# A change to a kernel

A Trainium2 kernel in Tile. Each change is traced through the code before it is run; then its result is given, and at the end why.

## The inputs

From the reference program:

~~~python
D_MODEL = 1024
BATCH = 1
SEQ = 512
DEPTH = 1
ROPE_THETA = 500000.0
EPS = 1e-6
Q_BLOCK = 128
D_FF = 2816
MLA_HEADS = 8
MLA_Q_RANK = 256
MLA_KV_RANK = 128
MLA_NOPE = 64
MLA_ROPE = 32
MLA_V = 64
MLA_WIDTH = MLA_HEADS * MLA_V
DIFF_HEADS = 4
DIFF_HEAD_DIM = 64
DIFF_ROT = DIFF_HEAD_DIM // 4
DIFF_WIDTH = DIFF_HEADS * 2 * DIFF_HEAD_DIM
IN_SPLITS = (MLA_Q_RANK, MLA_KV_RANK, MLA_ROPE, DIFF_WIDTH, DIFF_WIDTH, DIFF_WIDTH, D_MODEL, D_MODEL)
IN_COLS = sum(IN_SPLITS)
kernel_name = "hybrid_mla_diffattn_gated_macaron"
_first_inputs = setup_inputs
_narrow_inputs = setup_inputs
~~~

The reference program's inputs, by name, type and shape:

~~~text
x: float32 [1, 512, 1024]
positions: int32 [1, 512]
ffn1_norm: float32 [1, 1024]
ffn1_w_gate: float32 [1, 1024, 2816]
ffn1_w_up: float32 [1, 1024, 2816]
ffn1_w_down: float32 [1, 2816, 1024]
mix_norm: float32 [1, 1024]
w_in: float32 [1, 1024, 4000]
mla_q_norm: float32 [1, 256]
mla_w_uq: float32 [1, 256, 768]
mla_kv_norm: float32 [1, 128]
mla_w_ukv: float32 [1, 128, 1024]
diff_lam_q1: float32 [1, 64]
diff_lam_k1: float32 [1, 64]
diff_lam_q2: float32 [1, 64]
diff_lam_k2: float32 [1, 64]
diff_subln: float32 [1, 128]
w_proj_mla: float32 [1, 512, 1024]
w_proj_diff: float32 [1, 512, 1024]
w_out: float32 [1, 1024, 1024]
ffn2_norm: float32 [1, 1024]
ffn2_w_gate: float32 [1, 1024, 2816]
ffn2_w_up: float32 [1, 1024, 2816]
ffn2_w_down: float32 [1, 2816, 1024]
final_norm: float32 [1024]
~~~

## The kernel

This version passes the check below.

~~~python
import math
from contextlib import ExitStack
import concourse.bass as bass
import concourse.tile as tile
from concourse import mybir
from concourse._compat import with_exitstack
F32 = mybir.dt.float32
F32R = mybir.dt.float32r
I32 = mybir.dt.int32
AF = mybir.ActivationFunctionType
ALU = mybir.AluOpType
AX = mybir.AxisListType
P = 128
T = 512
NB = T // P
DM = 1024
KT = DM // P
FF = 2816
FT = FF // P
EPS = 1e-6
NH = 8
NOPE = 64
ROPE = 32
VD = 64
DH = 4
HD = 64
ROT = 16
MLA_SCALE = (NOPE + ROPE) ** -0.5
DIFF_SCALE = HD ** -0.5
LAM_INIT = 0.8 - 0.6 * math.exp(-0.3 * 0)
TWO_PI = 2.0 * math.pi
C1 = 6.28125
C2 = TWO_PI - C1
PI_LO = 3.1415925
MAGIC = 12582912.0
RSQRT_MAGIC = float(0x5F3759DF)
BIG = 1e30
def as_f32(ap):
    return ap.bitcast(F32)
@with_exitstack
def hybrid_layer_kernel(ctx: ExitStack, tc: tile.TileContext, x, positions,
                        ffn1_norm, ffn1_w_gate, ffn1_w_up, ffn1_w_down, mix_norm, w_in,
                        mla_q_norm, mla_w_uq, mla_kv_norm, mla_w_ukv,
                        diff_lam_q1, diff_lam_k1, diff_lam_q2, diff_lam_k2, diff_subln,
                        w_proj_mla, w_proj_diff, w_out,
                        ffn2_norm, ffn2_w_gate, ffn2_w_up, ffn2_w_down, final_norm,
                        rope_const, out):
    nc = tc.nc
    vec, act, pool, pe = nc.vector, nc.scalar, nc.gpsimd, nc.tensor
    const = ctx.enter_context(tc.tile_pool(name="const", bufs=1))
    small = ctx.enter_context(tc.tile_pool(name="small", bufs=4))
    wraw = ctx.enter_context(tc.tile_pool(name="wraw", bufs=2))
    wspl = ctx.enter_context(tc.tile_pool(name="wspl", bufs=3))
    psum = ctx.enter_context(tc.tile_pool(name="psum", bufs=2, space=bass.MemoryType.PSUM))
    BANKS = dict(gb=3, sc=2, tp=2, pv=1)
    def bank(tag="gb"):
        return psum.tile([P, T], F32, name="bank_" + tag, tag=tag, bufs=BANKS[tag])
    ident = const.tile([P, P], F32, name="ident")
    pool.memset(ident, 1.0)
    pool.affine_select(out=ident, in_=ident, compare_op=ALU.is_equal, fill=0.0, base=0,
                       pattern=[[-1, P]], channel_multiplier=1)
    ones = const.tile([P, 1], F32, name="ones")
    pool.memset(ones, 1.0)
    cmask = const.tile([P, T], F32, name="cmask")
    pool.memset(cmask, 0.0)
    pool.affine_select(out=cmask[:, T - P:T], in_=cmask[:, T - P:T], compare_op=ALU.is_ge, fill=-BIG,
                       base=0, pattern=[[-1, P]], channel_multiplier=1)
    def load(view, eng=None):
        _, a, b = view.shape
        t = wraw.tile([P, a, b], F32, name="raw", tag="raw")
        (eng or nc.sync).dma_start(out=t, in_=view)
        return t
    def split(src, shape=None):
        shape = list(shape or src.shape)
        hi = wspl.tile(shape, F32R, name="whi", tag="whi")
        lo = wspl.tile(shape, F32R, name="wlo", tag="wlo")
        act.copy(hi, src)
        vec.tensor_tensor(out=lo, in0=src, in1=as_f32(hi), op=ALU.subtract)
        return hi, lo
    def kview(w, c0, c1):
        return w[0].rearrange("(a p) n -> p a n", p=P)[:, :, c0:c1]
    def mm3(ps, wh, wl, xh, xl, start, stop):
        pe.matmul(ps, wl, xh, start=start, stop=False)
        pe.matmul(ps, wh, xh, start=False, stop=False)
        pe.matmul(ps, wh, xl, start=False, stop=stop)
    def gemm(ps, whl, sel, xs):
        wh, wl = whl
        n = len(xs)
        for k, (xh, xl) in enumerate(xs):
            mm3(ps, sel(wh, k), sel(wl, k), xh, xl, k == 0, k == n - 1)
    def kcols(w, k):
        return w[:, k, :]
    GROWS = 28
    grow = const.tile([GROWS, P], F32, name="grow")
    r0 = 0
    gcol = {}
    for name, ap, n in (("ffn1", ffn1_norm, 8), ("mix", mix_norm, 8), ("ffn2", ffn2_norm, 8),
                        ("q", mla_q_norm, 2), ("kv", mla_kv_norm, 1), ("sub", diff_subln, 1)):
        act.dma_start(out=grow[r0:r0 + n, :], in_=ap.rearrange("o (a p) -> (o a) p", p=P))
        gcol[name] = r0
        r0 += n
    def rsqrt_cols(ssq, inv_n, n, name):
        v = small.tile([P, n], F32, name="rs_v")
        vec.tensor_scalar(out=v, in0=ssq, scalar1=inv_n, scalar2=EPS, op0=ALU.mult, op1=ALU.add)
        i = small.tile([P, n], I32, name="rs_i")
        vec.tensor_scalar(out=i, in0=v.bitcast(I32), scalar1=1, scalar2=None, op0=ALU.logical_shift_right)
        y = small.tile([P, n], F32, name=name, tag="rs_y")
        vec.tensor_scalar(out=y.bitcast(I32), in0=i, scalar1=-1.0, scalar2=RSQRT_MAGIC,
                          op0=ALU.mult, op1=ALU.add)
        h = small.tile([P, n], F32, name="rs_h")
        vec.tensor_scalar(out=h, in0=v, scalar1=-0.5, scalar2=None, op0=ALU.mult)
        for _ in range(3):
            t = small.tile([P, n], F32, name="rs_t")
            vec.tensor_tensor(out=t, in0=y, in1=y, op=ALU.mult)
            vec.tensor_tensor(out=t, in0=t, in1=h, op=ALU.mult)
            vec.scalar_tensor_tensor(out=y, in0=t, scalar=1.5, in1=y, op0=ALU.add, op1=ALU.mult)
        return y
    def bcast_cols(r):
        ps = bank("sc")
        for tb in range(NB):
            pe.matmul(ps[:, tb * P:(tb + 1) * P], r[:, tb:tb + 1].broadcast_to([P, P]), ident,
                      start=True, stop=True)
        return ps
    def ssq_cols(sq):
        ps = bank("sc")
        for tb in range(NB):
            pe.matmul(ps[:, tb:tb + 1], sq[:, tb * P:(tb + 1) * P], ones, start=True, stop=True)
        return ps[:, 0:NB]
    Rb = const.tile([P, T], F32, name="Rb")
    dram = ctx.enter_context(tc.tile_pool(name="dram", bufs=1, space=bass.MemoryType.DRAM))
    x1d = dram.tile([KT, P, T], F32, name="x1d")
    xg_stack = ExitStack()
    xgp = xg_stack.enter_context(tc.tile_pool(name="xgp", bufs=KT))
    ffn1_stack = ExitStack()
    xpool = ffn1_stack.enter_context(tc.tile_pool(name="xpool", bufs=1))
    work = ffn1_stack.enter_context(tc.tile_pool(name="work", bufs=2))
    xt = [xpool.tile([P, T], F32, name=f"xt{k}") for k in range(KT)]
    def gain_split(src, gain):
        xh = xgp.tile([P, T], F32R, name="xh", tag="xh")
        xl = xgp.tile([P, T], F32R, name="xl", tag="xl")
        act.activation(xh, src, AF.Copy, scale=gain)
        vec.scalar_tensor_tensor(out=xl, in0=src, scalar=gain, in1=as_f32(xh), op0=ALU.mult, op1=ALU.subtract)
        return xh, xl
    def set_R(r):
        ps = bcast_cols(r)
        vec.tensor_copy(Rb, ps)
    tbl = ExitStack()
    tcs = tbl.enter_context(tc.tile_pool(name="tcs", bufs=1, side="right"))
    tbl_a = ExitStack()
    tqk = tbl_a.enter_context(tc.tile_pool(name="tqk", bufs=1, side="right"))
    with tc.tile_pool(name="xnat", bufs=1) as xnp:
        gc = const.tile([P, GROWS], F32, name="gc")
        xn = xnp.tile([P, NB, DM], F32, name="xn")
        for c in range(4):
            cs = slice(c * 256, (c + 1) * 256)
            nc.sync.dma_start(out=xn[:, :, cs], in_=x[0].rearrange("(b p) d -> p b d", p=P)[:, :, cs])
        gps = bank("pv")
        pe.transpose(gps[:, 0:GROWS], grow, ident[0:GROWS, 0:GROWS])
        vec.tensor_copy(gc, gps[:, 0:GROWS])
        def gain(name, k):
            c = gcol[name] + k
            return gc[:, c:c + 1]
        xg = []
        for k in range(KT):
            ps = bank(("sc", "tp")[k % 2])
            for tb in range(NB):
                pe.transpose(ps[:, tb * P:(tb + 1) * P], xn[:, tb, k * P:(k + 1) * P], ident)
            xg.append(gain_split(ps, gain("ffn1", k)))
            if k % 2:
                act.copy(xt[k], ps)
            else:
                vec.tensor_copy(xt[k], ps)
        ssq = small.tile([P, NB], F32, name="ssq0")
        for tb in range(NB):
            junk = xnp.tile([P, DM], F32, name="junk", tag="junk")
            act.activation(junk, xn[:, tb, :], AF.Square, accum_out=ssq[:, tb:tb + 1])
        set_R(rsqrt_cols(ssq, 1.0 / DM, NB, "r0"))
    def sumsq_add(work, acc, k, src):
        if k == 0:
            vec.tensor_tensor(out=acc, in0=src, in1=src, op=ALU.mult)
        else:
            sq = work.tile([P, T], F32, name="sq", tag="sq")
            act.activation(sq, src, AF.Square)
            vec.tensor_tensor(out=acc, in0=acc, in1=sq, op=ALU.add)
    def ffn_up(work, hp, w_gate, w_up, xg, extra=None):
        hs = []
        for f2 in range(FT // 2):
            if extra is not None:
                extra(f2)
            raw_g = load(kview(w_gate, f2 * 256, (f2 + 1) * 256))
            raw_u = load(kview(w_up, f2 * 256, (f2 + 1) * 256))
            for s in range(2):
                ps_g, ps_u = bank(), bank()
                gemm(ps_g, split(raw_g[:, :, s * P:(s + 1) * P]), kcols, xg)
                gemm(ps_u, split(raw_u[:, :, s * P:(s + 1) * P]), kcols, xg)
                g = work.tile([P, T], F32, name="g", tag="g")
                u = work.tile([P, T], F32, name="u", tag="u")
                vec.tensor_tensor(out=g, in0=ps_g, in1=Rb, op=ALU.mult)
                act.activation(g, g, AF.Silu)
                vec.tensor_tensor(out=u, in0=ps_u, in1=Rb, op=ALU.mult)
                vec.scalar_tensor_tensor(out=g, in0=g, scalar=0.5, in1=u, op0=ALU.mult, op1=ALU.mult)
                hh = hp.tile([P, T], F32R, name="hh", tag="hh")
                hl = hp.tile([P, T], F32R, name="hl", tag="hl")
                act.copy(hh, g)
                vec.tensor_tensor(out=hl, in0=g, in1=as_f32(hh), op=ALU.subtract)
                hs.append((hh, hl))
        return hs
    rc = const.tile([P, 20], F32, name="rc")
    act.dma_start(out=rc, in_=rope_const)
    tables = [(tqk if j < 3 else tcs).tile([P, T], F32, name=f"table{j}") for j in range(5)]
    t_even, t_odd, t_kr, t_cos, t_sin = tables
    def rope_table(f2):
        j = f2 - 2
        if not 0 <= j < 5:
            return
        c = rc[:, 4 * j:4 * j + 4]
        t = tables[j]
        pos = work.tile([P, T], I32, name="pos", tag="sq")
        act.dma_start(out=pos, in_=positions[0].partition_broadcast(P))
        a = work.tile([P, T], F32, name="ang", tag="g")
        kk = work.tile([P, T], F32, name="kk", tag="u")
        vec.tensor_copy(a, pos)
        vec.tensor_scalar(out=a, in0=a, scalar1=c[:, 0:1], scalar2=None, op0=ALU.mult)
        vec.tensor_scalar(out=kk, in0=a, scalar1=c[:, 1:2], scalar2=1.0 / TWO_PI, op0=ALU.add, op1=ALU.mult)
        vec.tensor_scalar(out=kk, in0=kk, scalar1=MAGIC, scalar2=None, op0=ALU.add)
        vec.tensor_scalar(out=kk, in0=kk, scalar1=MAGIC, scalar2=None, op0=ALU.subtract)
        vec.scalar_tensor_tensor(out=a, in0=kk, scalar=-C1, in1=a, op0=ALU.mult, op1=ALU.add)
        vec.scalar_tensor_tensor(out=a, in0=kk, scalar=-C2, in1=a, op0=ALU.mult, op1=ALU.add)
        vec.tensor_scalar(out=a, in0=a, scalar1=c[:, 1:2], scalar2=PI_LO, op0=ALU.add, op1=ALU.min)
        vec.tensor_scalar(out=a, in0=a, scalar1=-PI_LO, scalar2=None, op0=ALU.max)
        act.activation(t, a, AF.Sin)
        vec.tensor_scalar(out=t, in0=t, scalar1=c[:, 2:3], scalar2=c[:, 3:4], op0=ALU.mult, op1=ALU.add)
    with tc.tile_pool(name="h1", bufs=FT) as hp:
        hs = ffn_up(work, hp, ffn1_w_gate, ffn1_w_up, xg, rope_table)
        xg = []
        acc = work.tile([P, T], F32, name="acc", tag="u")
        wd = ffn1_w_down[0].rearrange("(a p) n -> p a n", p=P)
        for n2 in range(KT // 2):
            pss = [bank(), bank()]
            for f0, f1 in ((0, 8), (8, 16), (16, 22)):
                raw = load(wd[:, f0:f1, n2 * 256:(n2 + 1) * 256])
                for s in range(2):
                    wh, wl = split(raw[:, :, s * P:(s + 1) * P])
                    for f in range(f0, f1):
                        mm3(pss[s], wh[:, f - f0, :], wl[:, f - f0, :], hs[f][0], hs[f][1], f == 0, f == FT - 1)
            for s in range(2):
                k = n2 * 2 + s
                vec.tensor_tensor(out=xt[k], in0=xt[k], in1=pss[s], op=ALU.add)
                pool.dma_start(out=x1d[k], in_=xt[k])
                xg.append(gain_split(xt[k], gain("mix", k)))
                sumsq_add(work, acc, k, xt[k])
    r1 = rsqrt_cols(ssq_cols(acc), 1.0 / DM, NB, "r1")
    r1c = const.tile([P, NB], F32, name="r1c")
    vec.tensor_copy(r1c, r1)
    set_R(r1)
    ffn1_stack.close()
    off = dict(cq=0, ckv=256, kr=384, dq=416, dk=928, dv=1440, gm=1952, gd=2976)
    mix = ExitStack()
    ymp = mix.enter_context(tc.tile_pool(name="ymp", bufs=NH // 2))
    ep = mix.enter_context(tc.tile_pool(name="ep", bufs=3))
    zp = mix.enter_context(tc.tile_pool(name="zp", bufs=2))
    qad = dram.tile([DH, 4, 64, T], F32, name="qad")
    kad = dram.tile([DH, 4, 64, T], F32, name="kad")
    kld = dram.tile([DH, P, T], F32, name="kld")
    gd_ = {nm: dram.tile([KT, P, T], F32, name=f"{nm}_d") for nm in ("gm", "gd")}
    dvd = dram.tile([P, DH, NB, 2, P], F32, name="dvd")
    mla = ExitStack()
    ml = mla.enter_context(tc.tile_pool(name="ml", bufs=1))
    lat = ExitStack()
    lt = lat.enter_context(tc.tile_pool(name="lt", bufs=1))
    tmp_stack = ExitStack()
    tp = tmp_stack.enter_context(tc.tile_pool(name="tp", bufs=1))
    for t in (t_kr, t_cos, t_sin):
        vec.tensor_tensor(out=t, in0=t, in1=Rb, op=ALU.mult)
    lamv = tp.tile([P, 4, HD], F32, name="lamv")
    for j, ap in enumerate((diff_lam_q1, diff_lam_k1, diff_lam_q2, diff_lam_k2)):
        act.dma_start(out=lamv[:, j, :], in_=ap[0].partition_broadcast(P))
    nlam = const.tile([P, 1], F32, name="nlam")
    lsum = small.tile([P, 2], F32, name="lsum")
    for j in range(2):
        lj = small.tile([P, HD], F32, name="lj", bufs=1)
        vec.tensor_tensor(out=lj, in0=lamv[:, 2 * j, :], in1=lamv[:, 2 * j + 1, :], op=ALU.mult)
        vec.tensor_reduce(out=lsum[:, j:j + 1], in_=lj, axis=AX.X, op=ALU.add)
    act.activation(lsum, lsum, AF.Exp)
    vec.tensor_tensor(out=nlam, in0=lsum[:, 0:1], in1=lsum[:, 1:2], op=ALU.subtract)
    vec.tensor_scalar(out=nlam, in0=nlam, scalar1=-1.0, scalar2=-LAM_INIT, op0=ALU.mult, op1=ALU.add)
    rep = tp.tile([P, P], F32, name="rep")
    vec.tensor_copy(rep[:, 0:32], ident[:, 0:32])
    for j in range(1, 4):
        vec.tensor_tensor(out=rep[:, 0:32], in0=rep[:, 0:32], in1=ident[:, 32 * j:32 * j + 32], op=ALU.add)
    for j in range(1, 4):
        vec.tensor_copy(rep[:, 32 * j:32 * j + 32], rep[:, 0:32])
    def lat_norm(pss, gname, inv_n, name):
        hls = []
        sqa = ep.tile([P, T], F32, name="lsq", tag="e")
        for j, ps in enumerate(pss):
            z = ep.tile([P, T], F32, name="z", tag="e")
            vec.tensor_tensor(out=z, in0=ps, in1=Rb, op=ALU.mult)
            zh = lt.tile([P, T], F32R, name=f"{name}h{j}")
            zl = lt.tile([P, T], F32R, name=f"{name}l{j}")
            g = gain(gname, j)
            act.activation(zh, z, AF.Copy, scale=g)
            vec.scalar_tensor_tensor(out=zl, in0=z, scalar=g, in1=as_f32(zh), op0=ALU.mult, op1=ALU.subtract)
            hls.append((zh, zl))
            if j == 0:
                act.activation(sqa, z, AF.Square)
            else:
                act.activation(z, z, AF.Square)
                vec.tensor_tensor(out=sqa, in0=sqa, in1=z, op=ALU.add)
        return hls, rsqrt_cols(ssq_cols(sqa), inv_n, NB, f"r_{name}")
    raw = load(kview(w_in, 0, 256))
    ps_c = [bank(), bank()]
    for j in range(2):
        gemm(ps_c[j], split(raw[:, :, j * P:(j + 1) * P]), kcols, xg)
    cq, rq = lat_norm(ps_c, "q", 1.0 / 256, "cq")
    rq_ps = bcast_cols(rq)
    for t in (t_even, t_odd):
        vec.tensor_tensor(out=t, in0=t, in1=rq_ps, op=ALU.mult)
    raw = load(kview(w_in, 256, 416))
    ps_c = bank()
    gemm(ps_c, split(raw[:, :, 0:P]), kcols, xg)
    ckv, rkv = lat_norm([ps_c], "kv", 1.0 / 128, "ckv")
    ch, cl = ckv[0]
    rkvb = lt.tile([P, T], F32, name="rkvb")
    vec.tensor_copy(rkvb, bcast_cols(rkv))
    wkr = tp.tile([P, KT, P], F32R, name="wkr")
    for d, s0, s1 in ((0, 0, 32), (32, 16, 32), (48, 0, 16)):
        n = s1 - s0
        src = raw[:, :, P + s0:P + s1]
        act.copy(wkr[:, :, d:d + n], src)
        vec.tensor_tensor(out=wkr[:, :, 64 + d:64 + d + n], in0=src, in1=as_f32(wkr[:, :, d:d + n]),
                          op=ALU.subtract)
    ps_k = bank()
    for k in range(KT):
        pe.matmul(ps_k, wkr[:, k, :], xg[k][0], start=(k == 0), stop=False)
        pe.matmul(ps_k, wkr[:, k, :], xg[k][1], start=False, stop=(k == KT - 1))
    krt = tp.tile([P, T], F32, name="krt")
    vec.tensor_tensor(out=krt, in0=ps_k, in1=t_kr, op=ALU.mult)
    ps_kr = bank()
    pe.matmul(ps_kr, rep, krt, start=True, stop=True)
    kt_h = [ml.tile([P, T], F32R, name=f"kth{o}") for o in range(2)]
    kt_l = [ml.tile([P, T], F32R, name=f"ktl{o}") for o in range(2)]
    for o in range(2):
        rows = slice(64, 128) if o == 0 else slice(0, 64)
        act.copy(kt_h[o][rows, :], ps_kr[rows, :])
        vec.tensor_tensor(out=kt_l[o][rows, :], in0=ps_kr[rows, :], in1=as_f32(kt_h[o][rows, :]), op=ALU.subtract)
    pss = [bank(t) for t in ("gb", "gb", "gb", "pv")]
    dvv = w_in[0].rearrange("(a p) n -> p a n", p=P)[:, :, off["dv"]:off["dv"] + 512]
    for k4 in range(2):
        raw = load(dvv[:, 4 * k4:4 * k4 + 4, :])
        for k2 in range(2):
            wh, wl = split(raw[:, 2 * k2:2 * k2 + 2, :])
            for kk in range(2):
                k = 4 * k4 + 2 * k2 + kk
                for tb in range(NB):
                    ts = slice(tb * P, (tb + 1) * P)
                    xh, xl = xg[k][0][:, ts], xg[k][1][:, ts]
                    pe.matmul(pss[tb], xh, wl[:, kk, :], start=(k == 0), stop=False)
                    pe.matmul(pss[tb], xh, wh[:, kk, :], start=False, stop=False)
                    pe.matmul(pss[tb], xl, wh[:, kk, :], start=False, stop=(k == KT - 1))
    for tb in range(NB):
        vh = zp.tile([P, T], F32R, name="vh", tag="zh")
        vl = zp.tile([P, T], F32R, name="vl", tag="zl")
        act.activation(vh, pss[tb], AF.Copy, scale=r1c[:, tb:tb + 1])
        vec.scalar_tensor_tensor(out=vl, in0=pss[tb], scalar=r1c[:, tb:tb + 1], in1=as_f32(vh),
                                 op0=ALU.mult, op1=ALU.subtract)
        nc.sync.dma_start(out=dvd[:, :, tb, 0, :], in_=as_f32(vh).rearrange("p (h c) -> p h c", c=P))
        nc.sync.dma_start(out=dvd[:, :, tb, 1, :], in_=as_f32(vl).rearrange("p (h c) -> p h c", c=P))
    tmp_stack.close()
    up_stack = ExitStack()
    up = up_stack.enter_context(tc.tile_pool(name="up", bufs=1))
    rawq = wraw.tile([P, 2, NH, NOPE + ROPE], F32, name="rawq", tag="raw")
    nc.sync.dma_start(out=rawq, in_=mla_w_uq[0].rearrange("(a p) (h c) -> p a h c", p=P, c=NOPE + ROPE))
    uqh = up.tile([P, 2, NH, P], F32R, name="uqh")
    uql = up.tile([P, 2, NH, P], F32R, name="uql")
    even = ((0, 0, 96), (96, 80, 96), (112, 64, 80))
    odd = ((64, 0, 64), (32, 64, 96), (0, 80, 96), (16, 64, 80))
    for a in range(2):
        for o, cs in ((0, even), (1, odd)):
            for d, s0, s1 in cs:
                dh = uqh[:, a, o::2, d:d + s1 - s0]
                src = rawq[:, a, o::2, s0:s1]
                act.copy(dh, src)
                vec.tensor_tensor(out=uql[:, a, o::2, d:d + s1 - s0], in0=src, in1=as_f32(dh), op=ALU.subtract)
    qf = []
    for h in range(NH):
        ps = bank()
        for a in range(2):
            mm3(ps, uqh[:, a, h, :], uql[:, a, h, :], cq[a][0], cq[a][1], a == 0, a == 1)
        q = ml.tile([P, T], F32, name=f"qf{h}")
        vec.tensor_tensor(out=q, in0=ps, in1=(t_even, t_odd)[h % 2], op=ALU.mult)
        qf.append(q)
    up_stack.close()
    up = up_stack.enter_context(tc.tile_pool(name="up_kv", bufs=1))
    rawkv = wraw.tile([P, NH, P], F32, name="rawkv", tag="raw")
    nc.sync.dma_start(out=rawkv, in_=mla_w_ukv[0].rearrange("p (h c) -> p h c", c=P))
    kvh = up.tile([P, 2, NH, NOPE], F32R, name="kvh")
    kvl = up.tile([P, 2, NH, NOPE], F32R, name="kvl")
    src = rawkv.rearrange("p h (g c) -> p g h c", g=2)
    act.copy(kvh, src)
    vec.tensor_tensor(out=kvl, in0=src, in1=as_f32(kvh), op=ALU.subtract)
    kf = []
    for pr in range(NH // 2):
        ps = bank()
        sel = slice(2 * pr, 2 * pr + 2)
        mm3(ps, kvh[:, 0, sel, :].rearrange("p h c -> p (h c)"), kvl[:, 0, sel, :].rearrange("p h c -> p (h c)"),
            ch, cl, True, True)
        k = ml.tile([P, T], F32, name=f"kf{pr}")
        vec.tensor_tensor(out=k, in0=ps, in1=rkvb, op=ALU.mult)
        kf.append(k)
    vt = ml.tile([P, NB, NH // 2, 2, P], F32R, name="vt")
    for tb in range(NB):
        ps = bank()
        ts = slice(tb * P, (tb + 1) * P)
        pe.matmul(ps, ch[:, ts], kvl[:, 1], start=True, stop=False)
        pe.matmul(ps, ch[:, ts], kvh[:, 1], start=False, stop=False)
        pe.matmul(ps, cl[:, ts], kvh[:, 1], start=False, stop=True)
        pv = ps.rearrange("p (a o c) -> p a o c", o=2, c=VD)
        for o in range(2):
            hi = vt[:, tb, :, o, o * 64:o * 64 + 64]
            lo = vt[:, tb, :, o, 64 - o * 64:128 - o * 64]
            act.activation(hi, pv[:, :, o, :], AF.Copy, scale=rkv[:, tb:tb + 1])
            vec.scalar_tensor_tensor(out=lo, in0=pv[:, :, o, :], scalar=rkv[:, tb:tb + 1], in1=as_f32(hi),
                                     op0=ALU.mult, op1=ALU.subtract)
    up_stack.close()
    lat.close()
    tbl_a.close()
    def softmax_block(ps, i, scale, nmax, den):
        n = (i + 1) * P
        e = ep.tile([P, T], F32, name="e", tag="e")
        vec.tensor_tensor_reduce(out=ps[:, 0:n], in0=ps[:, 0:n], in1=cmask[:, T - n:T], op0=ALU.add, op1=ALU.min,
                                 scale=-scale, scalar=3e38, accum_out=nmax)
        act.activation(e[:, 0:n], ps[:, 0:n], AF.Exp, bias=nmax, scale=-1.0, accum_out=den)
        return e
    ptp = mla.enter_context(tc.tile_pool(name="ptp", bufs=2))
    ym = []
    for pr in range(NH // 2):
        for o in range(2):
            rows = slice(o * 64, o * 64 + 64)
            act.copy(kt_h[o][rows, :], kf[pr][rows, :])
            vec.tensor_tensor(out=kt_l[o][rows, :], in0=kf[pr][rows, :], in1=as_f32(kt_h[o][rows, :]),
                              op=ALU.subtract)
        yf = ptp.tile([P, T], F32, name="yf", tag="yf", bufs=1)
        for o in range(2):
            h = 2 * pr + o
            qh = ptp.tile([P, T], F32R, name="qh", tag="qh")
            ql = ptp.tile([P, T], F32R, name="ql", tag="ql")
            act.copy(qh, qf[h])
            vec.tensor_tensor(out=ql, in0=qf[h], in1=as_f32(qh), op=ALU.subtract)
            pth = ptp.tile([P, 13, P], F32R, name="pth", tag="pth")
            ptl = ptp.tile([P, 13, P], F32R, name="ptl", tag="ptl")
            for i in range(NB):
                n = (i + 1) * P
                qs = slice(i * P, (i + 1) * P)
                ps = bank("sc")
                mm3(ps[:, 0:n], qh[:, qs], ql[:, qs], kt_h[o][:, 0:n], kt_l[o][:, 0:n], True, True)
                st = small.tile([P, 3], F32, name="st", tag="st", bufs=8)
                e = softmax_block(ps, i, MLA_SCALE, st[:, 0:1], st[:, 1:2])
                vec.reciprocal(st[:, 2:3], st[:, 1:2])
                vec.tensor_scalar(out=e[:, 0:n], in0=e[:, 0:n], scalar1=st[:, 2:3], scalar2=None, op0=ALU.mult)
                ps = bank("tp")
                for j in range(i + 1):
                    pe.transpose(ps[:, j * P:(j + 1) * P], e[:, j * P:(j + 1) * P], ident)
                pv = ps[:, 0:n].rearrange("p (j c) -> p j c", c=P)
                blocks = slice(i, i + 3 * i + 1, 3)
                act.copy(pth[:, blocks, :], pv)
                vec.tensor_tensor(out=ptl[:, blocks, :], in0=pv, in1=as_f32(pth[:, blocks, :]), op=ALU.subtract)
            ps = bank("pv")
            for j in range(NB):
                qs = slice(j * P, T)
                ks = slice(4 * j, 3 * j + NB)
                pe.matmul(ps[:, qs], vt[:, j, pr, o, :], pth[:, ks, :], start=(j == 0), stop=False)
                pe.matmul(ps[:, qs], vt[:, j, pr, o, :], ptl[:, ks, :], start=False, stop=(j == NB - 1))
            hi, lo = slice(o * 64, o * 64 + 64), slice(64 - o * 64, 128 - o * 64)
            act.copy(yf[hi, :], ps[lo, :])
            vec.tensor_tensor(out=yf[hi, :], in0=ps[hi, :], in1=yf[hi, :], op=ALU.add)
        yh = ymp.tile([P, T], F32R, name="ymh", tag="ymh")
        yl = ymp.tile([P, T], F32R, name="yml", tag="yml")
        act.copy(yh, yf)
        vec.tensor_tensor(out=yl, in0=yf, in1=as_f32(yh), op=ALU.subtract)
        ym.append((yh, yl))
    mla.close()
    def make_gates(nm):
        for n2 in range(KT // 2):
            raw = load(kview(w_in, off[nm] + n2 * 256, off[nm] + (n2 + 1) * 256))
            for s in range(2):
                ps = bank()
                gemm(ps, split(raw[:, :, s * P:(s + 1) * P]), kcols, xg)
                g = zp.tile([P, T], F32, name="gate", tag="z")
                vec.tensor_tensor(out=g, in0=ps, in1=Rb, op=ALU.mult)
                act.activation(g, g, AF.Tanh, scale=0.5)
                nc.sync.dma_start(out=gd_[nm][n2 * 2 + s], in_=g)
    make_gates("gm")
    sws = [zp.tile([P, T], F32, name=f"sw{j}", bufs=1) for j in range(2)]
    for t in sws:
        pool.memset(t, 0.0)
    raws = {}
    def diff_qk(h):
        h2, s = divmod(h, 2)
        for j, nm in enumerate(("dq", "dk")):
            if s == 0:
                raws[nm] = load(kview(w_in, off[nm] + h2 * 256, off[nm] + (h2 + 1) * 256))
            ps = bank()
            gemm(ps, split(raws[nm][:, :, s * P:(s + 1) * P]), kcols, xg)
            zr = zp.tile([P, T], F32, name="zr", bufs=1)
            act.copy(zr, ps)
            sw = sws[j]
            for r in (0, 64):
                nc.sync.dma_start(out=sw[r:r + 8, :], in_=zr[r + 8:r + 16, :])
                nc.sync.dma_start(out=sw[r + 8:r + 16, :], in_=zr[r:r + 8, :])
            z = zp.tile([P, T], F32, name="z")
            vec.tensor_tensor(out=z, in0=ps, in1=t_cos, op=ALU.mult)
            vec.tensor_tensor(out=sw, in0=sw, in1=t_sin, op=ALU.mult)
            vec.tensor_tensor(out=z, in0=z, in1=sw, op=ALU.add)
            zh = zp.tile([P, T], F32R, name="zh", tag="zh")
            zl = zp.tile([P, T], F32R, name="zl", tag="zl")
            act.copy(zh, z)
            vec.tensor_tensor(out=zl, in0=z, in1=as_f32(zh), op=ALU.subtract)
            hi = [as_f32(zh[64 * u:64 * u + 64, :]) for u in range(2)]
            if nm == "dq":
                for u in range(2):
                    nc.sync.dma_start(out=qad[h, 3 * u], in_=hi[u])
                nc.sync.dma_start(out=qad[h, 1:3].rearrange("s r t -> (s r) t"), in_=as_f32(zl))
            else:
                for u in range(4):
                    nc.sync.dma_start(out=kad[h, u], in_=hi[u // 2])
                nc.sync.dma_start(out=kld[h], in_=as_f32(zl))
    gp = mix.enter_context(tc.tile_pool(name="gp", bufs=1))
    df_stack = ExitStack()
    df = df_stack.enter_context(tc.tile_pool(name="df", bufs=2))
    subg = const.tile([P, 1], F32, name="subg")
    vec.tensor_scalar(out=subg, in0=gain("sub", 0), scalar1=1.0 - LAM_INIT, scalar2=None, op0=ALU.mult)
    yd = []
    for h in range(DH):
        diff_qk(h)
        qa = df.tile([P, 2, T], F32R, name="qa")
        ka = df.tile([P, 2, T], F32R, name="ka")
        kl = df.tile([P, T], F32R, name="kl")
        dv = df.tile([P, NB, 2 * P], F32R, name="dv")
        act.dma_start(out=as_f32(qa), in_=qad[h].rearrange("(s a) r t -> (a r) s t", s=2))
        act.dma_start(out=as_f32(ka), in_=kad[h].rearrange("(s a) r t -> (a r) s t", s=2))
        act.dma_start(out=as_f32(kl), in_=kld[h])
        act.dma_start(out=as_f32(dv), in_=dvd[:, h].rearrange("p b u c -> p b (u c)"))
        o4 = df.tile([P, NB, P], F32, name="o4")
        hst = small.tile([P, 8, NB], F32, name="hst", bufs=2)
        for i in range(NB):
            n = (i + 1) * P
            qs = slice(i * P, (i + 1) * P)
            es = []
            for s in range(2):
                rs = slice(s * 64, s * 64 + 64)
                ps = bank("sc")
                pe.matmul(ps[:, 0:n], qa[:, s, qs], ka[:, s, 0:n], start=True, stop=False)
                pe.matmul(ps[:, 0:n], qa[rs, s, qs], kl[rs, 0:n], start=False, stop=True)
                es.append(softmax_block(ps, i, DIFF_SCALE, hst[:, s, i:i + 1], hst[:, 2 + s, i:i + 1]))
            e1, e2 = es
            c = hst[:, 4, i:i + 1]
            vec.reciprocal(c, hst[:, 3, i:i + 1])
            vec.tensor_scalar(out=c, in0=c, scalar1=hst[:, 2, i:i + 1], scalar2=nlam, op0=ALU.mult, op1=ALU.mult)
            vec.scalar_tensor_tensor(out=e1[:, 0:n], in0=e2[:, 0:n], scalar=c, in1=e1[:, 0:n],
                                     op0=ALU.mult, op1=ALU.add)
            pt = [df.tile([P, T], F32R, name=f"pt{s}") for s in range(2)]
            ps = bank("tp")
            for j in range(i + 1):
                pe.transpose(ps[:, j * P:(j + 1) * P], e1[:, j * P:(j + 1) * P], ident)
            act.copy(pt[0][:, 0:n], ps[:, 0:n])
            vec.tensor_tensor(out=pt[1][:, 0:n], in0=ps[:, 0:n], in1=as_f32(pt[0][:, 0:n]), op=ALU.subtract)
            ps = bank("pv")
            for j in range(i + 1):
                for s in range(2):
                    pe.matmul(ps[:, 0:2 * P], pt[s][:, j * P:(j + 1) * P], dv[:, j, :],
                              start=(j == 0 and s == 0), stop=(j == i and s == 1))
            o = o4[:, i, :]
            act.copy(o, ps[:, P:2 * P])
            vec.tensor_tensor(out=o, in0=ps[:, 0:P], in1=o, op=ALU.add)
            osq = df.tile([P, P], F32, name="osq")
            act.activation(osq, o, AF.Square, accum_out=hst[:, 5, i:i + 1])
        r1_ = hst[:, 6, :]
        vec.reciprocal(r1_, hst[:, 2, :])
        vec.tensor_tensor(out=hst[:, 7, :], in0=r1_, in1=r1_, op=ALU.mult)
        vec.tensor_tensor(out=hst[:, 7, :], in0=hst[:, 7, :], in1=hst[:, 5, :], op=ALU.mult)
        rn = rsqrt_cols(hst[:, 7, :], 1.0 / (2 * HD), NB, "r_o")
        vec.tensor_tensor(out=rn, in0=rn, in1=r1_, op=ALU.mult)
        yps = bank("tp")
        for i in range(NB):
            vec.tensor_scalar(out=o4[:, i, :], in0=o4[:, i, :], scalar1=rn[:, i:i + 1], scalar2=None, op0=ALU.mult)
            pe.transpose(yps[:, i * P:(i + 1) * P], o4[:, i, :], ident)
        yh = gp.tile([P, T], F32R, name=f"ydh{h}")
        yl = gp.tile([P, T], F32R, name=f"ydl{h}")
        act.activation(yh, yps, AF.Copy, scale=subg)
        vec.scalar_tensor_tensor(out=yl, in0=yps, scalar=subg, in1=as_f32(yh), op0=ALU.mult, op1=ALU.subtract)
        yd.append((yh, yl))
    make_gates("gd")
    sums = [gp.tile([P, T], F32, name=f"sum{n}") for n in range(KT)]
    def project(wp, ys, nm, n2):
        raw = load(kview(wp, n2 * 256, (n2 + 1) * 256))
        for s in range(2):
            ps = bank()
            gemm(ps, split(raw[:, :, s * P:(s + 1) * P]), kcols, ys)
            n = n2 * 2 + s
            g = gp.tile([P, T], F32, name="gate", bufs=3)
            act.dma_start(out=g, in_=gd_[nm][n])
            if nm == "gm":
                vec.scalar_tensor_tensor(out=sums[n], in0=g, scalar=1.0, in1=ps, op0=ALU.add, op1=ALU.mult)
            else:
                vec.scalar_tensor_tensor(out=g, in0=g, scalar=1.0, in1=ps, op0=ALU.add, op1=ALU.mult)
                vec.tensor_tensor(out=sums[n], in0=sums[n], in1=g, op=ALU.add)
    for n2 in range(KT // 2):
        project(w_proj_mla, ym, "gm", n2)
    df_stack.close()
    tbl.close()
    mg = []
    mgs = ExitStack()
    x2p = ctx.enter_context(tc.tile_pool(name="x2p", bufs=1, side="right"))
    x2n = x2p.tile([P, NB, DM], F32, name="x2n")
    mgp = mgs.enter_context(tc.tile_pool(name="mgp", bufs=KT, side="right"))
    for n2 in range(KT // 2):
        project(w_proj_diff, yd, "gd", n2)
        for n in (2 * n2, 2 * n2 + 1):
            g = sums[n]
            mh = mgp.tile([P, T], F32R, name="mh")
            ml_ = mgp.tile([P, T], F32R, name="ml")
            act.copy(mh, g)
            vec.tensor_tensor(out=ml_, in0=g, in1=as_f32(mh), op=ALU.subtract)
            mg.append((mh, ml_))
    mix.close()
    xr = mgs.enter_context(tc.tile_pool(name="xr", bufs=3))
    acc = xr.tile([P, T], F32, name="acc2", bufs=1)
    xg = []
    for n2 in range(KT // 2):
        raw = load(kview(w_out, n2 * 256, (n2 + 1) * 256))
        for s in range(2):
            k = n2 * 2 + s
            xk = xr.tile([P, T], F32, name="xk")
            act.dma_start(out=xk, in_=x1d[k])
            ps = bank()
            gemm(ps, split(raw[:, :, s * P:(s + 1) * P]), kcols, mg)
            vec.scalar_tensor_tensor(out=xk, in0=ps, scalar=0.5, in1=xk, op0=ALU.mult, op1=ALU.add)
            xg.append(gain_split(xk, gain("ffn2", k)))
            sumsq_add(xr, acc, k, xk)
            ps = bank("tp")
            for tb in range(NB):
                pe.transpose(ps[:, tb * P:(tb + 1) * P], xk[:, tb * P:(tb + 1) * P], ident)
            act.copy(x2n[:, :, k * P:(k + 1) * P], ps.rearrange("p (b c) -> p b c", c=P))
    set_R(rsqrt_cols(ssq_cols(acc), 1.0 / DM, NB, "r2"))
    mgs.close()
    hp = ctx.enter_context(tc.tile_pool(name="h2", bufs=FT, side="right"))
    wk = ExitStack()
    hs = ffn_up(wk.enter_context(tc.tile_pool(name="work2", bufs=2)), hp, ffn2_w_gate, ffn2_w_up, xg)
    wk.close()
    xg_stack.close()
    fin = ctx.enter_context(tc.tile_pool(name="fin", bufs=1))
    gfin = fin.tile([P, DM], F32, name="gfin")
    act.dma_start(out=gfin, in_=final_norm.partition_broadcast(P))
    wd = ffn2_w_down[0].rearrange("(a p) n -> p a n", p=P)
    pss = [[bank(a), bank(b)] for a, b in (("sc", "sc"), ("tp", "tp"), ("pv", "gb"), ("gb", "gb"))]
    def down(tb, f, wh, wl, halves=(0, 1)):
        hh, hl = hs[f]
        ts = slice(tb * P, (tb + 1) * P)
        for half in halves:
            cs = slice(half * T, (half + 1) * T)
            ps = pss[tb][half]
            pe.matmul(ps, hh[:, ts], wl[:, cs], start=(f == 0), stop=False)
            pe.matmul(ps, hh[:, ts], wh[:, cs], start=False, stop=False)
            pe.matmul(ps, hl[:, ts], wh[:, cs], start=False, stop=(f == FT - 1))
    NLAST = 4
    last = []
    for f2 in range(FT // 2):
        raw = load(wd[:, 2 * f2:2 * f2 + 2, :])
        for s in range(2):
            f = 2 * f2 + s
            if f < FT - NLAST:
                wh, wl = split(raw[:, s, :])
                for tb in range(NB):
                    down(tb, f, wh, wl)
            else:
                wh = fin.tile([P, DM], F32R, name=f"lwh{f}")
                wl = fin.tile([P, DM], F32R, name=f"lwl{f}")
                act.copy(wh, raw[:, s, :])
                vec.tensor_tensor(out=wl, in0=raw[:, s, :], in1=as_f32(wh), op=ALU.subtract)
                last.append((f, wh, wl))
    for tb in range(NB):
        for half in range(2):
            for f, wh, wl in last:
                down(tb, f, wh, wl, (half,))
        xo = x2n[:, tb, :]
        fs = small.tile([P, 2], F32, name="fs")
        for half in range(2):
            cs = slice(half * T, (half + 1) * T)
            vec.tensor_tensor(out=xo[:, cs], in0=xo[:, cs], in1=pss[tb][half], op=ALU.add)
            junk = fin.tile([P, T], F32, name="junk", bufs=2)
            act.activation(junk, xo[:, cs], AF.Square, accum_out=fs[:, half:half + 1])
        fsum = small.tile([P, 1], F32, name="fsum")
        vec.tensor_tensor(out=fsum, in0=fs[:, 0:1], in1=fs[:, 1:2], op=ALU.add)
        rf = rsqrt_cols(fsum, 1.0 / DM, 1, "rf")
        for half in range(2):
            cs = slice(half * T, (half + 1) * T)
            vec.scalar_tensor_tensor(out=xo[:, cs], in0=xo[:, cs], scalar=rf, in1=gfin[:, cs],
                                     op0=ALU.mult, op1=ALU.mult)
            nc.sync.dma_start(out=out[0, tb * P:(tb + 1) * P, cs], in_=xo[:, cs])
_INS = ['x', 'positions', 'ffn1_norm', 'ffn1_w_gate', 'ffn1_w_up', 'ffn1_w_down', 'mix_norm', 'w_in',
        'mla_q_norm', 'mla_w_uq', 'mla_kv_norm', 'mla_w_ukv', 'diff_lam_q1', 'diff_lam_k1', 'diff_lam_q2',
        'diff_lam_k2', 'diff_subln', 'w_proj_mla', 'w_proj_diff', 'w_out', 'ffn2_norm', 'ffn2_w_gate',
        'ffn2_w_up', 'ffn2_w_down', 'final_norm']
_OUTS = [((1, T, DM), 'float32')]
def _rope_const():
    import numpy as np
    def freqs(rot):
        return np.power(5e5, -2.0 * np.arange(rot // 2) / rot)
    def rows(kinds):
        c = np.zeros((P, 4), np.float64)
        c[:, 3] = 0.0
        for p, (kind, f) in enumerate(kinds):
            if kind == "one":
                c[p] = (0, 0, 0, 1)
            elif kind == "zero":
                c[p] = (0, 0, 0, 0)
            elif kind == "cos":
                c[p] = (f, math.pi / 2, 1, 0)
            else:
                c[p] = (f, 0, 1, 0)
        return c
    f32_, f16_ = freqs(ROPE), freqs(ROT)
    one = [("one", 0)]
    cos32 = [("cos", f) for f in f32_] * 2
    sin32 = [("sin", -f) for f in f32_] + [("sin", f) for f in f32_]
    dcos = [("cos", f) for f in f16_] * 2 + one * (HD - ROT)
    dsin = [("sin", -f) for f in f16_] + [("sin", f) for f in f16_] + [("zero", 0)] * (HD - ROT)
    ts = (one * 64 + cos32 + sin32, sin32 + cos32 + one * 64, (cos32 + sin32) * 2, dcos * 2, dsin * 2)
    return np.ascontiguousarray(np.concatenate([rows(t) for t in ts], axis=1).astype(np.float32))
def kernel(**inputs):
    import numpy as _np
    import concourse.bacc as _bacc
    import concourse.tile as _tile
    from concourse.bass_utils import run_bass_kernel_spmd as _run
    nc = _bacc.Bacc("TRN2", target_bir_lowering=False, num_devices=1)
    arrays, args = {}, []
    feeds = [(n, _np.ascontiguousarray(inputs[n])) for n in _INS] + [("rope_const", _rope_const())]
    for name, a in feeds:
        arrays[f"in_{name}_dram"] = a
        args.append(nc.dram_tensor(f"in_{name}_dram", a.shape, mybir.dt.from_np(a.dtype), kind="ExternalInput").ap())
    for i, (shape, dtype) in enumerate(_OUTS):
        dt = mybir.dt.from_np(_np.dtype(dtype))
        args.append(nc.dram_tensor(f"out_{i}_dram", shape, dt, kind="ExternalOutput").ap())
    with _tile.TileContext(nc) as tc:
        hybrid_layer_kernel(tc, *args)
    r = _run(nc, [arrays], core_ids=[0])
    return r.results[0]["out_0_dram"]
~~~

## The check

Each version is built for the chip and then run in the instruction-level simulator with its race detector on. The run must end, and the outputs must be finite and agree with the reference within bounds. A version can fail by a data race, a semaphore race, a deadlock, NaN or inf, wrong values, a read of memory that it has not written, or a refusal by the build. The simulator fills memory that was never written with NaN and refuses most reads of bytes that still belong to an earlier tile. Tile gives a tile its slot at its first write; tiles of one tag take their slots in the order in which the code first writes them, while other ready work may be reordered; a deadlock over slots is found when the kernel is built.

## Change 1, to the kernel above

~~~diff
--- before.py
+++ after.py
@@ -151,9 +151,13 @@
     with tc.tile_pool(name="xnat", bufs=1) as xnp:
         gc = const.tile([P, GROWS], F32, name="gc")
         xn = xnp.tile([P, NB, DM], F32, name="xn")
+        xv = x[0].rearrange("(b p) d -> p b d", p=P)
+        early = []
         for c in range(4):
             cs = slice(c * 256, (c + 1) * 256)
-            nc.sync.dma_start(out=xn[:, :, cs], in_=x[0].rearrange("(b p) d -> p b d", p=P)[:, :, cs])
+            nc.sync.dma_start(out=xn[:, :, cs], in_=xv[:, :, cs])
+            if c < 2:
+                early.append(load(kview((ffn1_w_gate, ffn1_w_up)[c], 0, P)))
         gps = bank("pv")
         pe.transpose(gps[:, 0:GROWS], grow, ident[0:GROWS, 0:GROWS])
         vec.tensor_copy(gc, gps[:, 0:GROWS])
@@ -170,11 +174,16 @@
                 act.copy(xt[k], ps)
             else:
                 vec.tensor_copy(xt[k], ps)
-        ssq = small.tile([P, NB], F32, name="ssq0")
-        for tb in range(NB):
-            junk = xnp.tile([P, DM], F32, name="junk", tag="junk")
-            act.activation(junk, xn[:, tb, :], AF.Square, accum_out=ssq[:, tb:tb + 1])
-        set_R(rsqrt_cols(ssq, 1.0 / DM, NB, "r0"))
+        def first_R():
+            ssq = small.tile([P, NB], F32, name="ssq0")
+            for tb in range(NB):
+                junk = xnp.tile([P, DM], F32, name="junk", tag="junk")
+                act.activation(junk, xn[:, tb, :], AF.Square, accum_out=ssq[:, tb:tb + 1])
+            set_R(rsqrt_cols(ssq, 1.0 / DM, NB, "r0"))
+        ps_first = [bank(), bank()]
+        for w, ps in zip(early, ps_first):
+            gemm(ps, split(w), kcols, xg)
+        first_R()
     def sumsq_add(work, acc, k, src):
         if k == 0:
             vec.tensor_tensor(out=acc, in0=src, in1=src, op=ALU.mult)
@@ -182,41 +191,49 @@
             sq = work.tile([P, T], F32, name="sq", tag="sq")
             act.activation(sq, src, AF.Square)
             vec.tensor_tensor(out=acc, in0=acc, in1=sq, op=ALU.add)
-    def ffn_up(work, hp, w_gate, w_up, xg, extra=None):
+    def ffn_up(work, hp, w_gate, w_up, xg, first=None, extra=None):
         hs = []
-        for f2 in range(FT // 2):
+        def finish(ps_g, ps_u):
+            g = work.tile([P, T], F32, name="g", tag="g")
+            u = work.tile([P, T], F32, name="u", tag="u")
+            vec.tensor_tensor(out=g, in0=ps_g, in1=Rb, op=ALU.mult)
+            act.activation(g, g, AF.Silu)
+            vec.tensor_tensor(out=u, in0=ps_u, in1=Rb, op=ALU.mult)
+            vec.scalar_tensor_tensor(out=g, in0=g, scalar=0.5, in1=u, op0=ALU.mult, op1=ALU.mult)
+            hh = hp.tile([P, T], F32R, name="hh", tag="hh")
+            hl = hp.tile([P, T], F32R, name="hl", tag="hl")
+            act.copy(hh, g)
+            vec.tensor_tensor(out=hl, in0=g, in1=as_f32(hh), op=ALU.subtract)
+            hs.append((hh, hl))
+        f = 0
+        if first is not None:
+            finish(*first)
+            f = 1
+        while f < FT:
             if extra is not None:
-                extra(f2)
-            raw_g = load(kview(w_gate, f2 * 256, (f2 + 1) * 256))
-            raw_u = load(kview(w_up, f2 * 256, (f2 + 1) * 256))
-            for s in range(2):
+                extra(f)
+            n = 1 if f % 2 else 2
+            raw_g = load(kview(w_gate, f * P, (f + n) * P))
+            raw_u = load(kview(w_up, f * P, (f + n) * P))
+            for s in range(n):
                 ps_g, ps_u = bank(), bank()
                 gemm(ps_g, split(raw_g[:, :, s * P:(s + 1) * P]), kcols, xg)
                 gemm(ps_u, split(raw_u[:, :, s * P:(s + 1) * P]), kcols, xg)
-                g = work.tile([P, T], F32, name="g", tag="g")
-                u = work.tile([P, T], F32, name="u", tag="u")
-                vec.tensor_tensor(out=g, in0=ps_g, in1=Rb, op=ALU.mult)
-                act.activation(g, g, AF.Silu)
-                vec.tensor_tensor(out=u, in0=ps_u, in1=Rb, op=ALU.mult)
-                vec.scalar_tensor_tensor(out=g, in0=g, scalar=0.5, in1=u, op0=ALU.mult, op1=ALU.mult)
-                hh = hp.tile([P, T], F32R, name="hh", tag="hh")
-                hl = hp.tile([P, T], F32R, name="hl", tag="hl")
-                act.copy(hh, g)
-                vec.tensor_tensor(out=hl, in0=g, in1=as_f32(hh), op=ALU.subtract)
-                hs.append((hh, hl))
+                finish(ps_g, ps_u)
+            f += n
         return hs
     rc = const.tile([P, 20], F32, name="rc")
-    act.dma_start(out=rc, in_=rope_const)
+    pool.dma_start(out=rc, in_=rope_const)
     tables = [(tqk if j < 3 else tcs).tile([P, T], F32, name=f"table{j}") for j in range(5)]
     t_even, t_odd, t_kr, t_cos, t_sin = tables
-    def rope_table(f2):
-        j = f2 - 2
-        if not 0 <= j < 5:
+    def rope_table(f):
+        j = f // 2 - 2
+        if f % 2 or not 0 <= j < 5:
             return
         c = rc[:, 4 * j:4 * j + 4]
         t = tables[j]
         pos = work.tile([P, T], I32, name="pos", tag="sq")
-        act.dma_start(out=pos, in_=positions[0].partition_broadcast(P))
+        pool.dma_start(out=pos, in_=positions[0].partition_broadcast(P))
         a = work.tile([P, T], F32, name="ang", tag="g")
         kk = work.tile([P, T], F32, name="kk", tag="u")
         vec.tensor_copy(a, pos)
@@ -231,7 +248,7 @@
         act.activation(t, a, AF.Sin)
         vec.tensor_scalar(out=t, in0=t, scalar1=c[:, 2:3], scalar2=c[:, 3:4], op0=ALU.mult, op1=ALU.add)
     with tc.tile_pool(name="h1", bufs=FT) as hp:
-        hs = ffn_up(work, hp, ffn1_w_gate, ffn1_w_up, xg, rope_table)
+        hs = ffn_up(work, hp, ffn1_w_gate, ffn1_w_up, xg, ps_first, rope_table)
         xg = []
         acc = work.tile([P, T], F32, name="acc", tag="u")
         wd = ffn1_w_down[0].rearrange("(a p) n -> p a n", p=P)
@@ -274,7 +291,7 @@
         vec.tensor_tensor(out=t, in0=t, in1=Rb, op=ALU.mult)
     lamv = tp.tile([P, 4, HD], F32, name="lamv")
     for j, ap in enumerate((diff_lam_q1, diff_lam_k1, diff_lam_q2, diff_lam_k2)):
-        act.dma_start(out=lamv[:, j, :], in_=ap[0].partition_broadcast(P))
+        pool.dma_start(out=lamv[:, j, :], in_=ap[0].partition_broadcast(P))
     nlam = const.tile([P, 1], F32, name="nlam")
     lsum = small.tile([P, 2], F32, name="lsum")
     for j in range(2):
@@ -480,17 +497,15 @@
         vec.tensor_tensor(out=yl, in0=yf, in1=as_f32(yh), op=ALU.subtract)
         ym.append((yh, yl))
     mla.close()
-    def make_gates(nm):
-        for n2 in range(KT // 2):
-            raw = load(kview(w_in, off[nm] + n2 * 256, off[nm] + (n2 + 1) * 256))
-            for s in range(2):
-                ps = bank()
-                gemm(ps, split(raw[:, :, s * P:(s + 1) * P]), kcols, xg)
-                g = zp.tile([P, T], F32, name="gate", tag="z")
-                vec.tensor_tensor(out=g, in0=ps, in1=Rb, op=ALU.mult)
-                act.activation(g, g, AF.Tanh, scale=0.5)
-                nc.sync.dma_start(out=gd_[nm][n2 * 2 + s], in_=g)
-    make_gates("gm")
+    def make_gates(nm, n2):
+        raw = load(kview(w_in, off[nm] + n2 * 256, off[nm] + (n2 + 1) * 256))
+        for s in range(2):
+            ps = bank()
+            gemm(ps, split(raw[:, :, s * P:(s + 1) * P]), kcols, xg)
+            g = zp.tile([P, T], F32, name="gate", tag="z")
+            vec.tensor_tensor(out=g, in0=ps, in1=Rb, op=ALU.mult)
+            act.activation(g, g, AF.Tanh, scale=0.5)
+            nc.sync.dma_start(out=gd_[nm][n2 * 2 + s], in_=g)
     sws = [zp.tile([P, T], F32, name=f"sw{j}", bufs=1) for j in range(2)]
     for t in sws:
         pool.memset(t, 0.0)
@@ -525,6 +540,12 @@
                 for u in range(4):
                     nc.sync.dma_start(out=kad[h, u], in_=hi[u // 2])
                 nc.sync.dma_start(out=kld[h], in_=as_f32(zl))
+    make_gates("gm", 0)
+    make_gates("gm", 1)
+    make_gates("gm", 2)
+    diff_qk(0)
+    make_gates("gm", 3)
+    diff_qk(1)
     gp = mix.enter_context(tc.tile_pool(name="gp", bufs=1))
     df_stack = ExitStack()
     df = df_stack.enter_context(tc.tile_pool(name="df", bufs=2))
@@ -532,7 +553,6 @@
     vec.tensor_scalar(out=subg, in0=gain("sub", 0), scalar1=1.0 - LAM_INIT, scalar2=None, op0=ALU.mult)
     yd = []
     for h in range(DH):
-        diff_qk(h)
         qa = df.tile([P, 2, T], F32R, name="qa")
         ka = df.tile([P, 2, T], F32R, name="ka")
         kl = df.tile([P, T], F32R, name="kl")
@@ -590,7 +610,9 @@
         act.activation(yh, yps, AF.Copy, scale=subg)
         vec.scalar_tensor_tensor(out=yl, in0=yps, scalar=subg, in1=as_f32(yh), op0=ALU.mult, op1=ALU.subtract)
         yd.append((yh, yl))
-    make_gates("gd")
+        make_gates("gd", h)
+        if h + 2 < DH:
+            diff_qk(h + 2)
     sums = [gp.tile([P, T], F32, name=f"sum{n}") for n in range(KT)]
     def project(wp, ys, nm, n2):
         raw = load(kview(wp, n2 * 256, (n2 + 1) * 256))
@@ -651,7 +673,7 @@
     xg_stack.close()
     fin = ctx.enter_context(tc.tile_pool(name="fin", bufs=1))
     gfin = fin.tile([P, DM], F32, name="gfin")
-    act.dma_start(out=gfin, in_=final_norm.partition_broadcast(P))
+    pool.dma_start(out=gfin, in_=final_norm.partition_broadcast(P))
     wd = ffn2_w_down[0].rearrange("(a p) n -> p a n", p=P)
     pss = [[bank(a), bank(b)] for a, b in (("sc", "sc"), ("tp", "tp"), ("pv", "gb"), ("gb", "gb"))]
     def down(tb, f, wh, wl, halves=(0, 1)):
~~~

### Trace

1. Hunks, in order.
- Prologue: the `x` loads use `xv`; after chunks 0 and 1 a `load(kview(..., 0, P))` takes a tile of `wraw` tag `raw` (bufs=2).
- First R: Square and `set_R` go into `first_R()`, after two gemms into `ps_first`, two banks of tag `gb` (3 slots).
- `ffn_up`: the tail becomes `finish`; the loop steps over `f` by 1 or 2; new parameter `first`.
- `rope_table`: indexed by `f`; DMAs of `rc`, `pos`, `lamv` and `gfin` move from `act` to `pool`.
- `make_gates(nm, n2)`: one quarter per call (one `raw` tile, two `gb` banks, four splits).
- `diff_qk`: calls move earlier and are interleaved with `make_gates`; in the head loop, `make_gates("gd", h)` and `diff_qk(h + 2)` follow the head.

2. Early loads. `early` holds two `raw` tiles of 8×128 fp32, 4 KiB per partition, in the two slots. No other `raw` tile is written before `split(w)` reads both, so the next load (`ffn_up`, f=1) gets a slot once those four reads have finished. `kview` slices columns 0..127, the block f=0. Closed by `gemm(ps, split(w), kcols, xg)`, placed before any further `load`.

3. Does `ps_first` starve `gb`? It takes two of three banks. `first_R` uses `bcast_cols`, which takes `bank("sc")`, and `rsqrt_cols` takes no PSUM. Then `finish(*first)` reads both banks against `Rb`. At f=1 `ps_g` takes the third bank and `ps_u` waits on `ps_first[0]`, freed by `vec.tensor_tensor(out=g, in0=ps_g, in1=Rb, ...)`. That needs only `Rb`, which `first_R` writes earlier in the code. No cycle there. `xn` and `junk` are still inside the `with` when `first_R()` runs.

4. Loop trips, FFN1 with `first`: f=0 is done by `finish`; f=1 has n=1, columns 128..255; f=2 has n=2, columns 256..511; a middle trip f=10 covers 10 and 11; the last, f=20, covers 20 and 21, then f=22 ends. `hs` has 1+1+20 = 22 entries in order. FFN2 without `first`: f=0,2,...,20, always n=2, 22 entries. It passes neither `first` nor `extra`, both default None. `rope_table`: f=1 returns on `f % 2`; f=2 gives j=-1; f=4,6,8,10,12 give j=0..4; f=14 gives 5 and returns. All five tables are written. The positional call `..., xg, ps_first, rope_table)` matches `first=None, extra=None`.

5. DMAs moved to `pool`. Is an operand now illegal? Destinations are SBUF and sources DRAM, none of them PSUM; `final_norm` and the lambda vectors are repeated by a broadcast source, and the Trainium skill's DMA page allows a source to repeat. That page also says SWDGE accepts plain copies, and even casts. Vector work in a two-port mode can delay descriptor writing, which costs time only. The consumers of `rc`, `pos`, `lamv` and `gfin` are tracked through the same tiles. Nothing found.

6. Now the interleaving. `make_gates("gm", 0)`, 1 and 2 each load one `raw` tile and read it within the call through `split(raw[:, :, s * P:(s + 1) * P])`, so slots rotate. Then `diff_qk(0)`: `h2, s = divmod(0, 2)` gives (0, 0), so for both names `raws[nm] = load(kview(w_in, off[nm] + h2 * 256, ...))` runs. The `raw` order is gm0, gm1, gm2, dq, dk. After `diff_qk(0)` the two slots hold dq and dk.

7. When do dq and dk end? `diff_qk(1)` gives (0, 1): no load, but `split(raws[nm][:, :, s * P:(s + 1) * P])` reads columns 128..255 of the same two tiles. A slot is released only after all accessors of its tile, so neither is free until the splits of `diff_qk(1)` have run. In the version before, between `diff_qk(0)` and `diff_qk(1)` lay only head 0, whose loads go into `df` tiles and never through `load`.

8. Between them now stands `make_gates("gm", 3)`, whose first act is `raw = load(...)`, a third tile of tag `raw`. The pool line is `wraw = ... bufs=2`. So gm3's load waits for dq to be released, that is, for the two reads in `diff_qk(1)`: `act.copy(hi, src)` and the subtract into `lo`.

9. Can the scheduler run `diff_qk(1)`'s splits ahead of gm3's load to escape? The reads write fresh tiles of tags `whi` and `wlo` (bufs=3). Tiles of one tag are first written in code order. In code order the four gm3 tiles (two `whi`, two `wlo`) come before those of `diff_qk(1)`. The first gm3 `whi` is written by `act.copy(hi, src)` with `src` in gm3's `raw`, which is not loaded. Thus: gm3 load → release of dq → `diff_qk(1)` split → its `whi` turn → gm3's `whi` write → gm3 load. The cycle is closed, whatever the number of free `whi` slots.

10. Is there a side door? A larger `raw` count does not appear: `load` allocates with `tag="raw"` and no `bufs` override. The tile sizes do not matter, as slots are sized to the largest. The two dictionary entries are the same Python tiles, not reloads. So no schedule gets past this point.

11. The same shape recurs: after head 0 come `make_gates("gd", 0)` and `diff_qk(2)`, which loads new dq and dk; after head 1, `make_gates("gd", 1)` loads a `raw` tile before `diff_qk(3)` has read them. It is a second occurrence, met only later.

12. Remaining places. `sws` is zeroed before any `diff_qk`, and its remaining rows are multiplied by table rows that are 0 outside the rotation, so they stay 0. `qad[h]` and `kad[h]` have an index per head, written before the head's loads in code order. `t_cos`, `t_sin` and `xg` are still open. `gd_["gd"]` is fully written with h=0..3 before `project(..., "gd", ...)`. Numerically nothing would be wrong if it ran.

13. Weighing. The prologue, the FFN loop and the queue moves close. The `raw` slots do not: two slots, two tiles live across a third load, with tag order preventing the reads from going first. This holds on every schedule, and a slot deadlock is found at build time, before any simulated value. The forecast is a deadlock reported by the build over tag `raw` at `make_gates("gm", 3)`.

Verdict before the run: it deadlocks (chance of passing: 3 in 100).

### Result

The version deadlocked.

~~~text
DeadlockException: Deadlock detected!
Tile raw_4201 (needed by I-4202, InstDMACopy from kernel.py::71) is waiting for a slot of tag 'raw' (without tag= or offset=, a tile's tag is its name) of pool 'wraw' (bufs=2); all of that tag's slots are held by raw_4103, raw_4151.
Tile gate_5632 (needed by I-5633, InstDMACopy from kernel.py::624) is waiting for a slot of tag 'gate' (without tag= or offset=, a tile's tag is its name) of pool 'gp' (bufs=3); all of that tag's slots are held by gate_5570, gate_5590, gate_5612.
Tile dv_5301 (needed by I-5305, InstDMACopy from kernel.py::563) is waiting for a slot of tag 'dv' (without tag= or offset=, a tile's tag is its name) of pool 'df' (bufs=2); all of that tag's slots are held by dv_4717, dv_5056.
If the tiles on a line above must be live at the same time, raise bufs= for their tag or give some of them another tag.
  line 767, in kernel: with _tile.TileContext(nc) as tc:
~~~

## Trying a fix

Steps 7 to 9 found this fault, and step 11 its recurrence: raw_4201 is the tile of `make_gates("gm", 3)`; raw_4103 and raw_4151 are the dq and dk tiles that fill `bufs=2`. A 128-column load per head ends each tile's use within its call.

~~~diff
--- before.py
+++ after.py
@@ -510,12 +510,9 @@
     for t in sws:
         pool.memset(t, 0.0)
-    raws = {}
     def diff_qk(h):
-        h2, s = divmod(h, 2)
         for j, nm in enumerate(("dq", "dk")):
-            if s == 0:
-                raws[nm] = load(kview(w_in, off[nm] + h2 * 256, off[nm] + (h2 + 1) * 256))
+            raw = load(kview(w_in, off[nm] + h * P, off[nm] + (h + 1) * P))
             ps = bank()
-            gemm(ps, split(raws[nm][:, :, s * P:(s + 1) * P]), kcols, xg)
+            gemm(ps, split(raw), kcols, xg)
             zr = zp.tile([P, T], F32, name="zr", bufs=1)
             act.copy(zr, ps)
~~~

Each `raw` tile is now read only by splits in the call that loads it, so no later load waits on a later reader, in the gm3, gd0 and gd1 places alike. Columns `h * P` to `(h + 1) * P` are those each head read before. The tile takes 4 KiB in the existing 8 KiB slot, so no space is added. What remains is a second fault in the interleaving or prologue that the build stopped short of; the recount finds none. Chance of passing: 90 in 100.

The patched version passed the check.

The pass confirms that the patch cures the fault for the check, though the patched version was not run on a chip. The interleaving stays. Given up are the shared 256-column loads: `diff_qk` now issues eight loads instead of four. "Each `raw` tile is now read only by splits" holds in `diff_qk`; elsewhere `act.copy(wkr[:, :, d:d + n], src)` reads one too. At gd0 nothing was held across the load. No other place needs mending.

## Why change 1 failed

Two rules given with the check decide the case: tiles of one tag are first written in code order, and other work may be reordered. Reads that would free a slot cannot go early when they write a tag whose turn comes after the waiting load's own splits. Before the change the same `raws` lines were safe, because only one head's attention work (head 0 or head 2), with no call of `load`, lay between the two `diff_qk` calls of a pair. The message's lines on `gate` and `dv` name waits that followed from the `raw` cycle: the patch leaves their `bufs` as they were, and the build passes.

On a chip. The build stops while the instructions are being ordered, so no program exists and nothing reaches a chip.

The trace in hindsight. The forecast was right. Steps 7 to 9 decided it.

One number in step 1 is false: "four splits" per `make_gates` call. The loop `for s in range(2)` calls `split` once a trip, so there are two splits, making four tiles, as step 9 counts.

The second occurrence in step 11 (`make_gates("gd", 1)` before `diff_qk(3)`) is real in the printed code, but the build's message does not show it separately. The patched version lacks it, because every `diff_qk` call there loads its own tiles.

The patched version keeps the prologue, the FFN loop and the DMAs moved to `pool`, so its pass settles the doubts of steps 2 to 5 and 12 for the check.

To carry over. When calls are interleaved in a Tile kernel, find each tile kept in Python across calls and count the loads of its tag between first and last use: when the held tiles fill all `bufs` slots of the tag, one more load deadlocks the build if its own reads write tiles of a tag whose turns come before those of the releasing reads.
